# A change to a kernel

A Trainium2 kernel in Tile. Each change is traced through the code before it is run; then its result is given, and at the end why.

## The inputs

From the reference program:

~~~python
D_MODEL = 1024
BATCH = 1
SEQ = 512
DEPTH = 2
HEAD_DIM = 64
D_MIX = D_MODEL
N_HEADS_FOX = D_MIX // (2 * HEAD_DIM)
N_HEADS_DIL = D_MIX // (2 * HEAD_DIM)
D_FOX = N_HEADS_FOX * HEAD_DIM
D_DIL = N_HEADS_DIL * HEAD_DIM
N_IN = 4 * D_FOX + N_HEADS_FOX + 4 * D_DIL
PLE_DIM = 256
ROPE_THETA = 500000.0
ROPE_DIM = HEAD_DIM // 4
DILATED_PATTERNS = ((128, 1), (512, 4), (2048, 16))
BLOCK = 128
EPS = 1e-6
NEG = -1e30
FORGET_BIAS_INIT = 3.0
kernel_name = "fox_dilated_hybrid_heads"
_drawn_inputs = setup_inputs
def setup_inputs(seed: int = 0) -> dict:
    key = jax.random.key(seed)
    ks = jax.random.split(key, 12)
    f32 = jnp.float32
    x = jax.random.normal(ks[0], (BATCH, SEQ, D_MODEL), f32)
    p = jax.random.normal(ks[1], (DEPTH, BATCH, SEQ, PLE_DIM), f32)
    positions = jnp.broadcast_to(jnp.arange(SEQ, dtype=jnp.int32), (BATCH, SEQ))
    norm_g = 1.0 + 0.05 * jax.random.normal(ks[2], (DEPTH, D_MODEL), f32)
    w_in = jax.random.normal(ks[3], (DEPTH, D_MODEL, N_IN), f32) * D_MODEL ** -0.5
    b_f = FORGET_BIAS_INIT + 0.1 * jax.random.normal(ks[4], (DEPTH, N_HEADS_FOX), f32)
    qk_norm_g = 1.0 + 0.05 * jax.random.normal(ks[5], (DEPTH, 4, HEAD_DIM), f32)
    w_out = jax.random.normal(ks[6], (DEPTH, D_MIX, D_MODEL), f32) * D_MIX ** -0.5
    w_ple = jax.random.normal(ks[7], (DEPTH, PLE_DIM, D_MODEL), f32) * PLE_DIM ** -0.5
    ple_norm_g = 1.0 + 0.05 * jax.random.normal(ks[8], (DEPTH, D_MODEL), f32)
    w_ple_gate = jax.random.normal(ks[9], (DEPTH, D_MODEL, D_MODEL), f32) * D_MODEL ** -0.5
    return {"x": x, "p": p, "positions": positions, "norm_g": norm_g, "w_in": w_in,
            "b_f": b_f, "qk_norm_g": qk_norm_g, "w_out": w_out, "w_ple": w_ple,
            "ple_norm_g": ple_norm_g, "w_ple_gate": w_ple_gate}
def setup_inputs(seed=0):
    import zlib
    import numpy as np
    out = dict(_drawn_inputs(seed))
    spreads = {}
    factors = {'norm_g': 3.386, 'b_f': 57.072, 'qk_norm_g': 5.062, 'ple_norm_g': 15.858}
    for name, (base, spread) in spreads.items():
        noise = np.random.default_rng([zlib.crc32(name.encode()), seed]).standard_normal(out[name].shape)
        drawn = base * np.exp(spread * noise) if base else spread * noise
        out[name] = __import__('jax').numpy.asarray(drawn.astype(out[name].dtype))
    for name, factor in factors.items():
        out[name] = (out[name] * factor).astype(out[name].dtype)
    return out
~~~

## The kernel

This version passes the check below. Parts that the changes do not touch are left out, as marked.

~~~python
import math
from contextlib import ExitStack
import numpy as np
import concourse.bass as bass
import concourse.tile as tile
from concourse import mybir
F32 = mybir.dt.float32
F32R = mybir.dt.float32r
I32 = mybir.dt.int32
AF = mybir.ActivationFunctionType
ALU = mybir.AluOpType
AX = mybir.AxisListType
PSUM = bass.MemoryType.PSUM
P = 128
S = 512
D = 1024
DEPTH = 2
NK = D // P
NT = S // P
NPAIR = 8
NDIL = 4
# ... lines 22 to 26 left out
SLOT = 3 * QW0
# ... lines 28 to 32 left out
C2S, C3A, C3B, CG = 5, 1, 7, 5
LATE = 0
PA, PB, PC = 0, 1, 2
# ... lines 36 to 39 left out
    for _ in range(5):
# ... lines 41 to 47 left out
def constants():
    i = np.arange(P)[:, None]
    j = np.arange(P)[None, :]
    ident = (i == j).astype(np.float32)
    causal = np.where(j <= i, 0.0, BIG)
    mf = np.concatenate([np.zeros((P, 3 * P)), causal], axis=1)
    blocks = []
# ... lines 55 to 66 left out
class Weights:
    def __init__(self, nc, wp, rp, specs):
        self.nc, self.wp, self.rp, self.specs = nc, wp, rp, specs
        self.n_dma = self.n_conv = 0
        self.raw = {}
        self.tiles = {}
        self.own = {}
        self.at = (0, 0)
        self.by_slice = 0
        self.slots = []
        self.freed = set()
    def load(self):
# ... lines 79 to 81 left out
        name, src = self.specs[i]
        n = src.shape[1] * src.shape[2]
        r = self.rp.tile([P, SLOT], F32, tag="raw", name="raw")
        self.nc.sync.dma_start(r[:, :n].rearrange("p (a b) -> p a b", a=src.shape[1]), src)
        self.raw[i] = (r, n)
        self.n_dma += 1
        return True
    def slice_load(self):
        i, k = self.at
        name, src = self.specs[i]
# ... lines 92 to 94 left out
            self.raw[i] = (self.rp.tile([P, SLOT], F32, tag="raw", name="raw"), n)
            self.n_dma = i + 1
        self.nc.sync.dma_start(self.raw[i][0][:, k * m:(k + 1) * m], src[:, k, :])
        self.at = (i, k + 1) if k + 1 < src.shape[1] else (i + 1, 0)
    def slice_conv(self):
        i, k = self.n_conv, self.by_slice
        name, src = self.specs[i]
# ... lines 102 to 105 left out
        hi, lo = self.cur
# ... lines 107 to 112 left out
    def slot(self, name, a, n):
        hi = self.wp.tile([P, SLOT], F32R, tag="whi", name="whi")
        lo = self.wp.tile([P, SLOT], F32R, tag="wlo", name="wlo")
        self.tiles[name] = (hi[:, :n].rearrange("p (a b) -> p a b", a=a),
                            lo[:, :n].rearrange("p (a b) -> p a b", a=a))
        self.slots.append(name)
        return hi, lo
    def split(self, hi, lo, r):
        eng = self.nc.gpsimd if self.n_conv in ON_POOL else self.nc.vector
        self.nc.scalar.activation(hi, r, AF.Copy)
        eng.tensor_tensor(lo, r, hi.bitcast(F32), op=ALU.subtract)
# ... lines 124 to 130 left out
    def pump(self, count=1):
        for _ in range(count):
            if not self.ready():
                return
            self.conv()
    def conv(self):
# ... lines 137 to 140 left out
        name, src = self.specs[i]
        r, n = self.raw.pop(i)
        a = src.shape[1]
        if name in self.own:
            for k, (hi, lo) in enumerate(zip(*self.own[name])):
                self.split(hi, lo, r[:, k * n // a:(k + 1) * n // a])
        else:
            hi, lo = self.slot(name, a, n)
            self.split(hi[:, :n], lo[:, :n], r[:, :n])
        self.n_conv += 1
        while self.load():
            pass
    def get(self, name):
        while name not in self.tiles:
            assert self.ready(), name
            self.conv()
        return self.tiles[name]
    def done(self, name):
        self.freed.add(name)
def trunk(tc, ap):
    nc = tc.nc
    V, A, G, T = nc.vector, nc.scalar, nc.gpsimd, nc.tensor
    ctx = ExitStack()
    with ctx:
        cp = ctx.enter_context(tc.tile_pool(name="cp", bufs=1))
        wp = ctx.enter_context(tc.tile_pool(name="wp", bufs=NSLOT))
        rp = ctx.enter_context(tc.tile_pool(name="rp", bufs=NRAW))
        zp = ctx.enter_context(tc.tile_pool(name="zp", bufs=5))
# ... lines 169 to 179 stand in the diff
                src = ap["wq0"][l] if p == 0 else ap["wq"][l, p - 1]
                for s, (k0, k1) in enumerate(((0, 3), (3, 6), (6, 8))):
                    specs.append((("q", l, p, s), src[:, k0:k1, :]))
                specs.append((("g", l, p), ap["wg"][l, p]))
            for d in range(NK):
                specs.append((("o", l, d), ap["wo"][l, d]))
            specs.append((("pt", l), ap["pT"][l]))
            for d in range(NK):
                if d % 4 == 0:
                    specs.append((("p", l, d // 4), ap["wple"][l, d // 4]))
                specs.append((("pg", l, d), ap["wpg"][l, d]))
        W = Weights(nc, wp, rp, specs)
        X = [cp.tile([P, NK, S], F32R, name=f"X{i}") for i in range(2)]
        Y = [cp.tile([P, NK, S], F32R, name=f"Y{i}") for i in range(2)]
        U = [cp.tile([P, S], F32, name=f"U{i}") for i in range(NK)]
        cst = cp.tile([P, NCST], F32, name="cst")
        ident = cst[:, 0:P]
        mask_fox = cst[:, P:P + S]
        mask_dil = cst[:, P + S:P + 2 * S]
        tri = cp.tile([P, 5 * P], F32R, name="tri")
        lf = cp.tile([P, NT, 40], F32R, name="lf")
        invf = cp.tile([P, 8], F32, name="invf")
        gn = cp.tile([P, DEPTH, NK], F32, name="gn")
        gp = cp.tile([P, DEPTH, NK], F32, name="gp")
        gq = cp.tile([P, DEPTH, 4], F32, name="gq")
        gr = cp.tile([P, DEPTH, 2, 16], F32, name="gr")
        bf = cp.tile([P, DEPTH, 8], F32, name="bf")
        posi = cp.tile([P, NT], I32, name="posi")
        cosT = cp.tile([P, NT, 8], F32, name="cosT")
        sinT = cp.tile([P, NT, 8], F32, name="sinT")
        nsinT = cp.tile([P, NT, 8], F32, name="nsinT")
        Cg = cp.tile([P, NT, 4, 16], F32, name="Cg")
        Sg = cp.tile([P, NT, 4, 16], F32, name="Sg")
        mhalf = cp.tile([P, 1], F32, name="mhalf")
        ones1 = cp.tile([P, 1], F32, name="ones1")
        acc = cp.tile([P, S], F32, name="acc")
        Rh = cp.tile([P, S], F32, name="Rh")
# ... lines 217 to 224 stand in the diff
        C2 = cp.tile([40, S], F32R, name="C2")
        fx = cp.tile([P, NT, 8], F32, name="fx")
        hs = dp.tile([NK, P, S], F32, name="hs")
        ang = cp.tile([P, NT, 8], F32, name="ang")
        quarter = cp.tile([P, 1], F32, name="quarter")
        def rope_angles():
            pf = sp.tile([P, NT], F32, tag="pf", name="pf", bufs=1)
            G.tensor_copy(pf, posi)
            G.tensor_tensor(ang, pf[:, :, None].to_broadcast([P, NT, 8]),
                            invf[:, None, :].to_broadcast([P, NT, 8]), op=ALU.mult)
            magic = 1.5 * 2.0 ** 23
            two_pi = float(np.float32(2.0 * math.pi))
            kk, pr = sinT, cosT
            for parts in (two_pi_parts(), (two_pi, 2.0 * math.pi - two_pi)):
                G.tensor_scalar(kk, ang, 1.0 / (2.0 * math.pi), magic, op0=ALU.mult, op1=ALU.add)
                G.tensor_scalar(kk, kk, magic, 1.0, op0=ALU.subtract, op1=ALU.mult)
                for c in parts:
                    G.tensor_scalar(pr, kk, c, 1.0, op0=ALU.mult, op1=ALU.mult)
                    G.tensor_tensor(ang, ang, pr, op=ALU.subtract)
            G.tensor_scalar(ang, ang, PI_SAFE, -PI_SAFE, op0=ALU.min, op1=ALU.max)
            G.memset(quarter, HALF_PI)
        xs = ap["xT"]
        warm = QQ[0]
        V.memset(ones1, 0.0)
        V.memset(warm.bitcast(F32), 0.0)
        wps = ptile(psM, "psM")
        A.activation(mhalf, ones1, AF.Exp)
        for i in range(WARM):
            T.matmul(wps, warm[:, :P], warm, start=True, stop=True)
        A.dma_start(gn, ap["gn"])
        A.dma_start(posi, ap["pos"])
        for d in range(NK):
            nc.sync.dma_start(U[d], xs[d])
            if d < 6:
                W.slice_load()
        for i, v in enumerate(INV_FREQ):
            G.memset(invf[:, i:i + 1], v)
# ... lines 262 to 276 stand in the diff
            for l in range(DEPTH):
                a = ap["qkg"]
                nc.sync.dma_start(gr[:, l], bass.AP(tensor=a.tensor, offset=a.offset + (l * 4 + 2) * HD,
                                              ap=[[0, P], [HD, 2], [1, 16]]))
                a = ap["bf"]
                nc.sync.dma_start(bf[:, l], bass.AP(tensor=a.tensor, offset=a.offset + l * 8,
                                              ap=[[0, P], [1, 8]]))
        def scale_columns():
            V.scalar_tensor_tensor(tri[:, P:2 * P], mask_fox[:, 3 * P:], 1.0, ident, op0=ALU.min,
                                   op1=ALU.add)
            for l in range(DEPTH):
                for kind in (2, 3):
                    for b in (0, 64):
                        V.memset(gq[b:b + 16, l, kind:kind + 1], 1.0)
                for kind in (0, 2):
                    V.tensor_scalar(gq[:, l, kind:kind + 1], gq[:, l, kind:kind + 1], -0.125, None,
                                    op0=ALU.mult)
        def rope_base(after):
            with tc.issue_after(after.ins):
                A.activation(sinT, ang, AF.Sin)
                A.activation(cosT, ang, AF.Abs)
                A.activation(cosT, cosT, AF.Sin, scale=-1.0, bias=quarter)
            V.tensor_scalar(nsinT, sinT, -1.0, None, op0=ALU.mult)
        def rope_tables(l):
            for kind in range(2):
                for half in range(2):
                    def out(tab):
                        return tab[:, :, kind * 2:kind * 2 + 2, half * 8:half * 8 + 8]
                    def b(t8):
                        return t8[:, :, None, :].to_broadcast([P, NT, 2, 8])
                    def g(h):
                        return gr[:, l, kind, h * 8:h * 8 + 8][:, None, None, :].to_broadcast(
                            [P, NT, 2, 8])
                    V.tensor_tensor(out(Cg), b(cosT), g(half), op=ALU.mult)
                    V.tensor_tensor(out(Sg), b(nsinT if half == 0 else sinT), g(1 - half),
                                    op=ALU.mult)
        def square_acc(h, d, E=V):
            if d == 0:
                A.activation(acc, h, AF.Square)
            else:
                sq = tp.tile([P, S], F32, tag="sqh", name="sqh")
                done = A.activation(sq, h, AF.Square)
                E.tensor_tensor(acc, acc, sq, op=ALU.add)
                return done
        def split_gh(dst, h, g, d):
            hi, lo = dst
            A.activation(hi[:, d], h, AF.Copy, scale=g)
            V.scalar_tensor_tensor(lo[:, d], h, g, hi[:, d].bitcast(F32), op0=ALU.mult,
                                   op1=ALU.subtract)
        def finish_stats(pool, tag):
            ps = ptile(pool, tag)
            for t in range(NT):
                T.matmul(ps[:, t:t + 1], acc[:, t * P:(t + 1) * P], ones1, start=True, stop=True)
            m = sp.tile([P, NT], F32, tag="m", name="m")
            r = sp.tile([P, NT], F32, tag="r", name="r")
            E = sp.tile([P, NT], F32, tag="E", name="E")
            rh = sp.tile([P, NT], F32, tag="rh", name="rh")
            V.tensor_scalar(m, ps[:, :NT], 1.0 / D, EPS, op0=ALU.mult, op1=ALU.add)
            G.tensor_tensor(r, m, mhalf.to_broadcast([P, NT]), op=ALU.pow)
            V.tensor_scalar(E, m, EPS, None, op0=ALU.mult)
            V.tensor_scalar(rh, r, 0.5, None, op0=ALU.mult)
            return r, E, rh
        def replicate(rh, pool, tag):
            ps = ptile(pool, tag)
            for t in range(NT):
                T.matmul(ps[:, t * P:(t + 1) * P], rh[:, t:t + 1].to_broadcast([P, P]), ident,
                         start=True, stop=True)
            A.activation(Rh, ps, AF.Copy)
        def mm3(out, lh, ll, rh_, rl, first, last):
            T.matmul(out, lh, rh_, start=first, stop=False)
            T.matmul(out, lh, rl, start=False, stop=False)
            T.matmul(out, ll, rh_, start=False, stop=last)
        def proj(l, p, t, u, ps, k0, k1):
            w = QW0 if p == 0 else QW
            for k in range(k0, k1):
                s, kk = min(k // 3, 2), k - 3 * min(k // 3, 2)
                wh, wl = W.get(("q", l, p, s))
                tk = slice(t * P, (t + 1) * P)
                mm3(ps[:, :w], u[0][:, k, tk], u[1][:, k, tk], wh[:, kk, :], wl[:, kk, :],
                    k == 0, k == NK - 1)
                if t == NT - 1 and k in (2, 5, 7):
                    W.done(("q", l, p, s))
        def evac_proj_a(l, p, t, ps, st):
# ... lines 360 to 363 left out
            V.tensor_scalar(ms, ms, 1.0 / HD, st["E"][:, t:t + 1], op0=ALU.mult, op1=ALU.add)
            f = sp.tile([P, 4], F32, tag="f", name="f")
            G.tensor_tensor(f, ms, mhalf.to_broadcast([P, 4]), op=ALU.pow)
            if p == 0:
                V.scalar_tensor_tensor(fx[:, t], ps[:, QW:QW0], st["r"][:, t:t + 1], bf[:, l],
                                       op0=ALU.mult, op1=ALU.add)
            v2 = V2[p % 2]
            vps = ps[:, 2 * P:QW].rearrange("p (h d) -> p h d", h=2)
            A.activation(v2[:, t, :, 0:HD], vps, AF.Copy, scale=st["r"][:, t:t + 1])
            V.scalar_tensor_tensor(v2[:, t, :, HD:P], vps, st["r"][:, t:t + 1],
                                   v2[:, t, :, 0:HD].bitcast(F32), op0=ALU.mult, op1=ALU.subtract)
            return f
        def evac_proj_b(l, p, t, ps, f):
            z = zp.tile([P, 4, HD], F32, tag="z", name="z")
            V.tensor_tensor(z, ps[:, :2 * P].rearrange("p (h d) -> p h d", h=4),
                            f[:, :, None].to_broadcast([P, 4, HD]), op=ALU.mult)
            if p < NDIL:
                E = V if t == NT - 1 or p == 0 else G
                tm = sp.tile([P, 4, 16], F32, tag="tm", name="tm", bufs=1)
                E.tensor_tensor(tm[:, :, 0:8], z[:, :, 8:16], Sg[:, t, :, 0:8], op=ALU.mult)
                E.tensor_tensor(tm[:, :, 8:16], z[:, :, 0:8], Sg[:, t, :, 8:16], op=ALU.mult)
                E.tensor_tensor(z[:, :, 0:16], z[:, :, 0:16], Cg[:, t], op=ALU.mult)
                E.tensor_tensor(z[:, :, 0:16], z[:, :, 0:16], tm, op=ALU.add)
            return z
        def gate_mm(l, p, u, ps, k0, k1):
            wh, wl = W.get(("g", l, p))
            for k in range(k0, k1):
                mm3(ps, wh[:, k, :], wl[:, k, :], u[0][:, k], u[1][:, k], k == 0, k == NK - 1)
            if k1 == NK:
                W.done(("g", l, p))
        def gate_evac(p, ps):
            gt = U[5 + p % 2]
            th = tp.tile([P, S], F32, tag="sqh", name="sqh")
            V.tensor_tensor(gt, ps, Rh, op=ALU.mult)
            A.activation(th, gt, AF.Tanh)
            V.scalar_tensor_tensor(gt, th, 1.0, gt, op0=ALU.add, op1=ALU.mult)
        def log_forget(l):
            t = [sp.tile([P, NT, 8], F32, tag=f"lf{i}", name=f"lf{i}", bufs=1) for i in range(4)]
            y, w, lw, e = t
            V.tensor_scalar(y, fx, -1.0, None, op0=ALU.mult)
            V.tensor_tensor(y, y, fx, op=ALU.max)
            A.activation(y, y, AF.Exp, scale=-1.0)
            V.tensor_scalar(w, y, 1.0, None, op0=ALU.add)
            A.activation(lw, w, AF.Ln)
            V.tensor_scalar(e, w, 1.0, None, op0=ALU.subtract)
            V.tensor_tensor(e, y, e, op=ALU.subtract)
            V.reciprocal(w, w)
            V.tensor_tensor(e, e, w, op=ALU.mult)
            V.tensor_tensor(lw, lw, e, op=ALU.add)
            V.scalar_tensor_tensor(fx, fx, 0.0, lw, op0=ALU.min, op1=ALU.subtract)
        def cumulate():
            ps = ptile(psM, "psM")
            A.activation(lf[:, :, 0:8], fx, AF.Copy)
            V.tensor_tensor(lf[:, :, 32:40], fx, lf[:, :, 0:8].bitcast(F32), op=ALU.subtract)
            for t in range(NT):
                n = max(NT - t, 2) * P
                T.matmul(ps[0:40, S - n:], lf[:, t], tri[:, P:P + n] if t < 3 else tri[:, :n],
                         start=(t == 0), stop=(t == NT - 1))
            c = tp.tile([8, S], F32, tag="ob", name="c")
            A.activation(c, ps[32:40], AF.Copy)
# ... lines 424 to 456 stand in the diff
            if qt == 2:
                return U[3 * j + 1][:, :384]
# ... lines 459 to 506 stand in the diff
                    q0 = min(kt, 2)
                    if kt < 3:
                        rhs = PT[i][:, KOFF[kt]:KOFF[kt] + NT - kt]
                    else:
                        rhs = PT[i][:, 0::10]
                    T.matmul(ps[:, q0 * P:], v2[:, kt, j], rhs, start=(kt == 0 and i == 0),
                             stop=(kt == NT - 1 and i == 1))
            b = slice(64 * j, 64 * j + 64)
            tm = tp.tile([HD, S], F32, tag="ob", name="ob")
            A.activation(tm, ps[64:128], AF.Copy)
            V.tensor_tensor(U[7][b], ps[0:64], tm, op=ALU.add)
            E = V if a == NPAIR - 1 else G
            E.tensor_tensor(U[7][b], U[7][b], U[5 + a % 2][b], op=ALU.mult)
        def att_o(a, dst):
            A.activation(dst[0][:, a], U[7], AF.Copy)
# ... lines 522 to 528 stand in the diff
            if d == 2:
                W.slice_load()
                W.slice_load()
                small_loads()
            tail = square_acc(U[d], d)
            if d == NK - 1:
                while W.load():
                    pass
                W.pump(PZ)
                stats0 = finish_stats(psS, "psS")
                rope_base(tail)
                rope_tables(0)
            for t in range(NT):
                proj(0, 0, t, gh, first[t], d, d + 1)
        for l in range(DEPTH):
            u = gh
            st = {}
            zs = {}
            cur = {}
            def pj(p, t, k0=0, k1=NK):
                if k0 == 0:
                    cur[t] = ptile(psA, "psA")
                proj(l, p, t, u, cur[t], k0, k1)
# ... lines 552 to 673 stand in the diff
                W.pump()
            nxt = Y if gh is X else X
            gps = {}
            pps = {}
            def pgate(d, k0, k1, c=slice(0, S)):
                if d not in gps:
                    gps[d] = ptile(psA, "psA")
                wh, wl = W.get(("pg", l, d))
                for k in range(k0, k1):
                    mm3(gps[d][:, c], wh[:, k, :], wl[:, k, :], pg[0][:, k, c], pg[1][:, k, c],
                        k == 0, k == NK - 1)
                if k1 == NK and c.stop == S:
                    W.done(("pg", l, d))
            def gated(d, c):
                th = tp.tile([P, S], F32, tag="sqh", name="sqh")
                V.tensor_tensor(th[:, c], gps[d][:, c], Rh[:, c], op=ALU.mult)
                A.activation(th[:, c], th[:, c], AF.Tanh)
                V.scalar_tensor_tensor(th[:, c], th[:, c], 1.0, pps[d][:, c], op0=ALU.add,
                                       op1=ALU.mult)
# ... lines 693 to 699 stand in the diff
                    mm3(pps[d], wh[:, k, c], wl[:, k, c], QQ[k], KK[k], k == 0, k == 1)
                if d % 4 == 3:
                    W.done(("p", l, d // 4))
            for d in range(NK):
                if d == 0:
                    ple(0)
                    pgate(0, 0, NK - 1)
                    ple(1)
                    pgate(1, 0, NK - 1)
                    pgate(0, NK - 1, NK)
                    _, _, rh = finish_stats(psM, "psM")
                    pgate(1, NK - 1, NK)
                    ple(2)
                    replicate(rh, psM, "psM")
                elif d > 1:
                    if d > 2:
                        ple(d)
                    if l < DEPTH - 1 or d < NK - 1:
                        pgate(d, 0, NK)
                if l < DEPTH - 1:
                    gated(d, slice(0, S))
                    nc.sync.dma_start(hs[d], U[d])
                    split_gh(nxt, U[d], gn[:, l + 1, d:d + 1], d)
                    square_acc(U[d], d)
                elif d < NK - 1:
                    gated(d, slice(0, S))
                    nc.sync.dma_start(ap["out"][d], U[d])
                else:
                    for c in (slice(0, 256), slice(256, S)):
# ... lines 729 to 731 left out
                W.pump()
            gh, oo = nxt, pg
def layout(inputs):
    f = {k: np.asarray(v) for k, v in inputs.items()}
    c = np.ascontiguousarray
    w = f["w_in"].reshape(DEPTH, NK, P, -1)
    w = w.transpose(0, 2, 1, 3)
    offs = {"q": (0, 2056), "k": (512, 2568), "v": (1024, 3080), "g": (1536, 3592)}
    def cols(kind, p):
        o = offs[kind][1] + p * P if p < NDIL else offs[kind][0] + (p - NDIL) * P
        return w[..., o:o + P]
    wq = [np.concatenate([cols("q", p), cols("k", p), cols("v", p)], axis=-1) for p in range(NPAIR)]
    wq0 = np.concatenate([wq[0], w[..., 2048:2056]], axis=-1)
    def tiles(a):
# ... lines 746 to 748 left out
    return {
        "xT": c(f["x"].reshape(S, D).T.reshape(NK, P, S)),
        "pT": c(f["p"].reshape(DEPTH, S, 2, P).transpose(0, 3, 2, 1)),
        "pos": c(f["positions"].reshape(NT, P).T),
        "gn": c(f["norm_g"].reshape(DEPTH, NK, P).transpose(2, 0, 1)),
        "gp": c(f["ple_norm_g"].reshape(DEPTH, NK, P).transpose(2, 0, 1)),
        "gq": c(np.concatenate([g, g], axis=-1).transpose(2, 0, 1)),
# ... lines 756 to 782 left out
~~~

## The check

Each version is built for the chip and then run in the instruction-level simulator with its race detector on. The run must end, and the outputs must be finite and agree with the reference within bounds. A version can fail by a data race, a semaphore race, a deadlock, NaN or inf, wrong values, a read of memory that it has not written, or a refusal by the build. The simulator fills memory that was never written with NaN and refuses most reads of bytes that still belong to an earlier tile. Tile gives a tile its slot at its first write; tiles of one tag take their slots in the order in which the code first writes them, while other ready work may be reordered; a deadlock over slots is found when the kernel is built. The race detector takes semaphore waits and drains, with what follows from them, as order. Queue order serves between TensorE's matmuls and transposes, except in the row-tile case below; on another engine it does not order a compute instruction's write after an earlier compute instruction's read, whatever the distance. It also counts as data races, when nothing orders them, two engines on one PSUM bank and 32-partition quadrant, reads included; two matmuls from different row tiles of one tiling mode into one bank and quadrant; and two Pool instructions in which different Q7 cores both read or both write the same 16 partitions, the cores being counted from each operand's start partition. A wait on an engine's compute instruction covers its earlier compute instructions. Most reads of SBUF or PSUM bytes last written under another tensor's name are refused, padding included.

## Change 1, to the kernel above

~~~diff
--- before.py
+++ after.py
@@ -169,11 +169,15 @@
         tp = ctx.enter_context(tc.tile_pool(name="tp", bufs=2))
         sp = ctx.enter_context(tc.tile_pool(name="sp", bufs=4))
         psA = ctx.enter_context(tc.tile_pool(name="psA", bufs=2, space=PSUM))
-        psM = ctx.enter_context(tc.tile_pool(name="psM", bufs=2, space=PSUM))
-        psS = ctx.enter_context(tc.tile_pool(name="psS", bufs=4, space=PSUM))
+        psM = ctx.enter_context(tc.tile_pool(name="psM", bufs=1, space=PSUM))
+        psS = ctx.enter_context(tc.tile_pool(name="psS", bufs=2, space=PSUM))
         dp = ctx.enter_context(tc.tile_pool(name="dp", bufs=1, space=bass.MemoryType.DRAM))
         def ptile(pool, tag):
-            return pool.tile([P, S], F32, tag=tag, name=tag)
+            if pool is psA:
+                return pool.tile([P, S], F32, tag=tag, name=tag)
+            return wide(pool, tag)[:, 0]
+        def wide(pool, tag):
+            return pool.tile([P, 2, S], F32, tag=tag, name=tag)
         specs = []
         for l in range(DEPTH):
             for p in range(NPAIR):
@@ -217,8 +221,7 @@
         V2 = [cp.tile([P, NT, 2, P], F32R, name=f"V2{i}") for i in range(2)]
         QQ = [cp.tile([P, S], F32R, name=f"QQ{i}") for i in range(2)]
         KK = [cp.tile([P, S], F32R, name=f"KK{i}") for i in range(2)]
-        KL = [cp.tile([P, S], F32R, name=f"KL{i}") for i in range(2)]
-        QA = [cp.tile([P, S], F32R, name=f"QA{i}") for i in range(2)]
+        CB = cp.tile([P, S], F32R, name="CB")
         PT = [cp.tile([P, 11, P], F32R, name=f"PT{i}") for i in range(2)]
         for l in range(DEPTH):
             W.own[("pt", l)] = (QQ, KK)
@@ -262,15 +265,12 @@
         rope_angles()
         V.memset(mhalf, -0.5)
         V.memset(ones1, 1.0)
+        G.memset(CB.bitcast(F32), 0.0)
         for j in range(2):
-            G.memset(KL[j].bitcast(F32), 0.0)
-            G.memset(QA[j].bitcast(F32), 0.0)
             G.memset(PT[j][:, 0].bitcast(F32), 0.0)
         G.memset(tri[:, 0:P].bitcast(F32), 0.0)
         G.memset(tri[:, 2 * P:].bitcast(F32), 1.0)
         G.memset(lf.bitcast(F32), 0.0)
-        G.memset(QA[0][64:66].bitcast(F32), 1.0)
-        G.memset(QA[1][0:2].bitcast(F32), 1.0)
         def small_loads():
             for dst, name in ((cst, "cst"), (gp, "gp"), (gq, "gq")):
                 nc.sync.dma_start(dst, ap[name])
@@ -424,33 +424,39 @@
             V.tensor_tensor(c, ps[0:8], c, op=ALU.add)
             A.activation(C2[0:8], c, AF.Copy)
             V.tensor_tensor(C2[32:40], c, C2[0:8].bitcast(F32), op=ALU.subtract)
+        HALF = (slice(0, 64), slice(64, P))
         def bias_rows(a):
-            for j, row in ((0, 64), (1, 0)):
+            for j in range(2):
                 h = 2 * (a - NDIL) + j
                 for i in range(2):
-                    A.dma_start(KL[j][row + i:row + i + 1].bitcast(F32),
+                    A.dma_start(CB[64 * j + i:64 * j + i + 1].bitcast(F32),
                                 C2[32 * i + h:32 * i + h + 1].bitcast(F32))
-        def att_qk(l, a, z):
+        def flip(dst, src):
+            for h in range(2):
+                T.transpose(dst[:, h], src[HALF[h]], ident[HALF[h], HALF[h]])
+        def att_z(z):
+            ps = wide(psM, "psM")
+            for t in range(NT):
+                for c in (0, 2):
+                    o = (c // 2 * NT + t) * 64
+                    flip(ps[:, :, o:o + 64], z[t][:, c:c + 2].rearrange("p h d -> p (h d)"))
+            return ps
+        def att_qk(l, a, ps):
             kinds = (2, 3) if a < NDIL else (0, 1)
-            pq, pk = ptile(psM, "psM"), ptile(psM, "psM")
-            for dst, c in ((pq, 0), (pk, 2)):
-                for t in range(NT):
-                    T.transpose(dst[:, t * P:(t + 1) * P],
-                                z[t][:, c:c + 2].rearrange("p h d -> p (h d)"), ident)
-            for j in range(2):
-                b = slice(64 * j, 64 * j + 64)
-                o = slice(64 * (1 - j), 64 * (1 - j) + 64)
-                sq_, sk = gq[b, l, kinds[0]:kinds[0] + 1], gq[b, l, kinds[1]:kinds[1] + 1]
-                A.activation(QQ[j][b], pq[b], AF.Copy, scale=sq_)
-                A.activation(KK[j][b], pk[b], AF.Copy, scale=sk)
-                A.activation(KK[j][o], KK[j][b].bitcast(F32), AF.Copy)
-                V.scalar_tensor_tensor(QQ[j][o], pq[b], sq_, QQ[j][b].bitcast(F32), op0=ALU.mult,
+            g = gq[:, l, kinds[0]:kinds[0] + 1]
+            src = ps[:, :, :256].rearrange("p h (t c) -> p h t c", t=NT)
+            hi, lo = (x.rearrange("p (t h c) -> p h t c", h=2, t=NT) for x in QQ)
+            A.activation(hi, src, AF.Copy, scale=g)
+            for h in range(2):
+                V.scalar_tensor_tensor(lo[:, h], src[:, h], g, hi[:, h].bitcast(F32), op0=ALU.mult,
                                        op1=ALU.subtract)
-                V.scalar_tensor_tensor(KL[j][b], pk[b], sk, KK[j][b].bitcast(F32), op0=ALU.mult,
-                                       op1=ALU.subtract)
-                if a >= NDIL:
-                    G.tensor_scalar(QA[j][b], QQ[j][b].bitcast(F32), 1.0, 1.0, op0=ALU.mult,
-                                    op1=ALU.mult)
+            g = gq[:, l, kinds[1]:kinds[1] + 1]
+            src = ps[:, :, 256:]
+            hi, lo = (x.rearrange("p (h c) -> p h c", h=2) for x in KK)
+            A.activation(hi, src, AF.Copy, scale=g)
+            V.scalar_tensor_tensor(lo, src, g, hi.bitcast(F32), op0=ALU.mult, op1=ALU.subtract)
+        def keys(x, j, nt):
+            return x.rearrange("p (h t c) -> p t h c", h=2, t=NT)[HALF[j], :nt]
         def pseg(j, qt):
             if qt == 3:
                 return U[3 * j][:, :]
@@ -459,48 +465,60 @@
             if qt == 1:
                 return U[2][:, 256 * j:256 * j + 256]
             return U[3 * j + 1][:, 384:512]
-        def att_s(a, j):
-            q2 = QQ[j] if a < NDIL else QA[j]
-            mask = mask_dil if a < NDIL else mask_fox
+        def att_s(a):
+            fox = a >= NDIL
+            mask = mask_fox if fox else mask_dil
+            low = tri[:, 2 * P:3 * P]
+            banks = [wide(psS, "psS") for _ in range(2)]
+            pm = wide(psM, "psM")
             tiles = {}
             for qt in (3, 2, 1, 0):
                 n = (qt + 1) * P
-                if qt != 0:
-                    bank = ptile(psS, "psS")
-                ps = bank[:, 256:512] if qt == 0 else bank[:, :n]
-                tiles[qt] = ps
-                nn = max(n, 256)
-                qs = slice(qt * P, (qt + 1) * P)
-                T.matmul(ps, QQ[j][:, qs], KK[j][:, :nn], start=True, stop=False)
-                T.matmul(ps, q2[:, qs], KL[j][:, :nn], start=False, stop=True)
+                nt = max(qt + 1, 2)
+                for j in range(2):
+                    tiles[(j, qt)] = (pm[:, j, 256:], pm[:, j, :256], banks[j][:, 1, :384],
+                                      banks[j][:, 0])[qt]
+                for i, (x, y) in enumerate(((0, 0), (0, 1), (1, 0), (2, 2))[:4 if fox else 3]):
+                    for j in range(2):
+                        if x == 2:
+                            lhs, rhs = low[HALF[j]], CB[HALF[j], :nt * P]
+                        else:
+                            lhs = QQ[x][HALF[j], qt * P:(qt + 1) * P]
+                            rhs = keys(KK[y], j, nt)
+                        T.matmul(tiles[(j, qt)], lhs, rhs, start=i == 0, stop=i == 2 + fox)
             for qt in (3, 2, 1, 0):
                 n = (qt + 1) * P
-                seg = pseg(j, qt)
-                mx = sp.tile([P, 1], F32, tag="mx", name="mx", bufs=8)
-                sm = sp.tile([P, 1], F32, tag="sm", name="sm", bufs=8)
-                V.tensor_tensor_reduce(seg, tiles[qt][:, :n], mask[:, S - n:], 1.0, 3e38, ALU.add,
-                                       ALU.min, mx)
-                A.activation(seg, seg, AF.Exp, bias=mx, scale=-1.0, accum_out=sm)
-                V.reciprocal(sm, sm)
-                G.tensor_scalar(seg, seg, sm, 1.0, op0=ALU.mult, op1=ALU.mult)
+                for j in range(2):
+                    seg = pseg(j, qt)
+                    mx = sp.tile([P, 1], F32, tag="mx", name="mx", bufs=8)
+                    sm = sp.tile([P, 1], F32, tag="sm", name="sm", bufs=8)
+                    V.tensor_tensor_reduce(seg, tiles[(j, qt)][:, :n], mask[:, S - n:], 1.0, 3e38,
+                                           ALU.add, ALU.min, mx)
+                    A.activation(seg, seg, AF.Exp, bias=mx, scale=-1.0, accum_out=sm)
+                    V.reciprocal(sm, sm)
+                    G.tensor_scalar(seg, seg, sm, 1.0, op0=ALU.mult, op1=ALU.mult)
         KOFF = (1, 5, 8, 10)
-        def att_tp(j):
-            banks = [ptile(psS, "psS") for _ in range(3)]
-            for kt in range(NT):
-                for qt in range(kt, NT):
-                    if kt < 3:
-                        dst = banks[kt][:, (qt - kt) * P:(qt - kt + 1) * P]
-                    else:
-                        dst = banks[2][:, 2 * P:3 * P]
-                    T.transpose(dst, pseg(j, qt)[:, kt * P:(kt + 1) * P], ident)
-            for kt, n in ((0, 4), (1, 3), (2, 3)):
-                src = banks[kt][:, :n * P]
-                hi = PT[0][:, KOFF[kt]:KOFF[kt] + n].rearrange("p a b -> p (a b)")
-                lo = PT[1][:, KOFF[kt]:KOFF[kt] + n].rearrange("p a b -> p (a b)")
+        def att_tp(last):
+            banks = [wide(psS, "psS") for _ in range(2)]
+            b0 = ptile(psM, "psM") if last else ptile(psA, "psA")
+            blocks = [[pseg(j, qt)[:, kt * P:(kt + 1) * P] for kt in range(NT)
+                       for qt in range(kt, NT)] for j in range(2)]
+            for j in range(2):
+                for i in range(2):
+                    T.transpose(b0[:, (2 * j + i) * P:(2 * j + i + 1) * P], blocks[j][i], ident)
+            for j in range(2):
+                for i in range(8):
+                    flip(banks[j][:, :, i * 64:i * 64 + 64], blocks[j][i + 2])
+            return [(b0[:, 2 * j * P:2 * (j + 1) * P].rearrange("p (a b) -> p a b", a=2),
+                     banks[j].rearrange("p h (a c) -> p h a c", a=8)) for j in range(2)]
+        def att_pt(banks):
+            whole, half = banks
+            h2 = [x[:, 3:11].rearrange("p a (h c) -> p h a c", h=2) for x in PT]
+            w2 = [x[:, 1:3] for x in PT]
+            for src, (hi, lo) in ((whole, w2), (half, h2)):
                 A.activation(hi, src, AF.Copy)
                 V.tensor_tensor(lo, src, hi.bitcast(F32), op=ALU.subtract)
-        def att_pv(a, j):
-            ps = ptile(psM, "psM")
+        def att_pv(a, j, ps):
             v2 = V2[a % 2]
             for i in range(2):
                 for kt in range(NT):
@@ -522,7 +540,10 @@
             V.tensor_tensor(dst[1][:, a], U[7], dst[0][:, a].bitcast(F32), op=ALU.subtract)
         gh, oo = X, Y
         stats0 = None
-        first = [ptile(psA, "psA") for _ in range(2)] + [ptile(psM, "psM") for _ in range(2)]
+        def four():
+            pm = wide(psM, "psM")
+            return [ptile(psA, "psA") for _ in range(2)] + [pm[:, i] for i in range(2)]
+        first = four()
         for d in range(NK):
             split_gh(gh, U[d], gn[:, 0, d:d + 1], d)
             W.slice_conv()
@@ -552,122 +573,129 @@
             def ev(p, t):
                 f = evac_proj_a(l, p, t, cur[t], st)
                 zs[(p, t)] = evac_proj_b(l, p, t, cur[t], f)
-            for p in range(NPAIR + 1):
-                a = p - 1
-                last = p == NPAIR
-                if p == 0:
-                    if l > 0:
-                        first = [ptile(pl, n) for pl, n in ((psA, "psA"), (psM, "psM"))
-                                 for _ in range(2)]
-                        for t in range(NT):
-                            proj(l, 0, t, u, first[t], 0, NK - 1)
-                        stats0 = finish_stats(psS, "psS")
-                        for t in range(NT):
-                            proj(l, 0, t, u, first[t], NK - 1, NK)
-                    st["r"], st["E"], rh = stats0
-                    W.pump(PA)
-                    W.pump(PB)
-                    for t in range(NT):
-                        cur[t] = first[t]
-                        ev(p, t)
-                        if t == 1:
-                            W.pump(PC)
-                    gps = ptile(psS, "psS")
-                    gate_mm(l, p, u, gps, 0, NK)
-                    replicate(rh, psS, "psS")
-                    if l == 0:
-                        scale_columns()
-                    gate_evac(p, gps)
-                    W.pump(2)
-                    continue
-                dps = {}
-                def part(d, k0, k1, pool=psA):
-                    if k0 == 0:
-                        dps[d] = ptile(pool, "psA" if pool is psA else "psS")
-                    wh, wl = W.get(("o", l, d))
-                    for k in range(k0, k1):
-                        mm3(dps[d], wh[:, k, :], wl[:, k, :], oo[0][:, k], oo[1][:, k], k == 0,
-                            k == NK - 1)
-                    if k1 == NK:
-                        W.done(("o", l, d))
-                if not last:
-                    if p == 2:
-                        log_forget(l)
-                    if p == 6 and l + 1 < DEPTH:
-                        rope_tables(l + 1)
-                    pj(p, 0)
-                    if p == 4:
-                        cumulate()
-                    if a == 0 and l > 0:
-                        V.memset(KL[0][64:66].bitcast(F32), 0.0)
-                        V.memset(KL[1][0:2].bitcast(F32), 0.0)
-                    if a >= NDIL:
-                        bias_rows(a)
+            dps = {}
+            def part(d, k0, k1, ps=None):
+                if k0 == 0:
+                    dps[d] = ptile(psA, "psA") if ps is None else ps
+                wh, wl = W.get(("o", l, d))
+                for k in range(k0, k1):
+                    mm3(dps[d], wh[:, k, :], wl[:, k, :], oo[0][:, k], oo[1][:, k], k == 0,
+                        k == NK - 1)
+                if k1 == NK:
+                    W.done(("o", l, d))
+            def zt(p):
+                return [zs[(p, t)] for t in range(NT)]
+            if l > 0:
+                first = four()
+                for t in range(NT):
+                    proj(l, 0, t, u, first[t], 0, NK - 1)
+                stats0 = finish_stats(psS, "psS")
+                for t in range(NT):
+                    proj(l, 0, t, u, first[t], NK - 1, NK)
+            st["r"], st["E"], rh = stats0
+            W.pump(PA)
+            W.pump(PB)
+            for t in range(NT):
+                cur[t] = first[t]
+                ev(0, t)
+                if t == 1:
+                    W.pump(PC)
+            gps = ptile(psS, "psS")
+            gate_mm(l, 0, u, gps, 0, NK)
+            replicate(rh, psS, "psS")
+            if l == 0:
+                scale_columns()
+            gate_evac(0, gps)
+            W.pump(2)
+            pj(1, 0)
+            W.pump()
+            ev(1, 0)
+            pqk = att_z(zt(0))
+            att_qk(l, 0, pqk)
+            tpb = None
+            for p in range(1, NPAIR):
+                a, b = p - 1, p - 2
+                if p == 3:
+                    log_forget(l)
+                if p == 7 and l + 1 < DEPTH:
+                    rope_tables(l + 1)
+                if p > 1:
+                    gate_mm(l, a, u, gps, CG, NK)
+                    att_pt(tpb[0])
+                    gate_evac(a, gps)
+                    att_qk(l, a, pqk)
+                    pv = wide(psM, "psM")
+                    att_pv(b, 0, pv[:, 0])
+                    pj(p, 0, 0, 4)
+                    att_pt(tpb[1])
                     W.pump()
+                    att_pv(b, 1, pv[:, 1])
+                    pj(p, 0, 4, NK)
                     ev(p, 0)
-                    if p > LATE:
-                        att_qk(l, a, [zs[(a, t)] for t in range(NT)])
+                    att_o(b, oo)
+                if p == 5:
+                    cumulate()
+                if a >= NDIL:
+                    bias_rows(a)
+                if p == 1:
                     pj(p, 1)
                     ev(p, 1)
-                    if p == LATE:
-                        att_qk(l, a, [zs[(a, t)] for t in range(NT)])
-                        pj(p, 2, 0, 4)
-                    att_s(a, 0)
-                    if p > LATE:
-                        pj(p, 2, 0, C2S)
-                        att_s(a, 1)
-                    pj(p, 2, C2S if p > LATE else 4, NK)
-                    if p == LATE:
-                        att_s(a, 1)
-                    ev(p, 2)
-                    pj(p, 3, 0, C3A)
-                    att_tp(0)
-                    pj(p, 3, C3A, C3B)
-                    W.pump()
-                    att_pv(a, 0)
-                    att_tp(1)
-                    pj(p, 3, C3B, NK)
-                    ev(p, 3)
-                    W.pump()
-                    if p < NPAIR - 1:
-                        gps = ptile(psA, "psA")
-                        gate_mm(l, p, u, gps, 0, CG)
-                        att_pv(a, 1)
-                        gate_mm(l, p, u, gps, CG, NK)
-                        att_o(a, oo)
-                        gate_evac(p, gps)
-                        W.pump()
-                    else:
-                        att_pv(a, 1)
-                        att_o(a, oo)
-                else:
-                    bias_rows(a)
-                    gps = ptile(psA, "psA")
-                    gate_mm(l, p - 1, u, gps, 0, NK)
-                    W.pump()
-                    att_qk(l, a, [zs[(a, t)] for t in range(NT)])
-                    gate_evac(p - 1, gps)
-                    part(0, 0, 3)
-                    W.pump()
-                    att_s(a, 0)
-                    part(0, 3, 7)
-                    att_s(a, 1)
-                    part(1, 0, 2)
-                    W.pump()
-                    att_tp(0)
-                    part(1, 2, 4)
-                    att_pv(a, 0)
-                    att_tp(1)
-                    part(1, 4, 7)
-                    att_pv(a, 1)
-                    part(2, 0, 7, psS)
-                    att_o(a, oo)
+                att_s(a)
+                if p > 1:
+                    pj(p, 1)
+                    ev(p, 1)
+                pj(p, 2)
+                ev(p, 2)
+                pj(p, 3, 0, 6)
+                W.pump()
+                pj(p, 3, 6, NK)
+                ev(p, 3)
+                W.pump()
+                gps = ptile(psA, "psA")
+                gate_mm(l, p, u, gps, 0, CG)
+                W.pump()
+                tpb = att_tp(False)
+                pqk = att_z(zt(p))
+            a, b = NPAIR - 1, NPAIR - 2
+            gate_mm(l, a, u, gps, CG, NK)
+            att_pt(tpb[0])
+            gate_evac(a, gps)
+            att_qk(l, a, pqk)
+            bias_rows(a)
+            pv = wide(psM, "psM")
+            att_pv(b, 0, pv[:, 0])
+            W.pump()
+            part(0, 0, 3)
+            att_pt(tpb[1])
+            W.pump()
+            att_pv(b, 1, pv[:, 1])
+            part(0, 3, 6)
+            att_o(b, oo)
+            att_s(a)
+            W.pump()
+            part(1, 0, 6)
+            part(0, 6, 7)
+            W.pump()
+            part(1, 6, 7)
+            tpb = att_tp(True)
+            att_pt(tpb[0])
+            tail = wide(psS, "psS")
+            part(2, 0, 3, tail[:, 0])
+            pv = wide(psM, "psM")
+            att_pv(a, 0, pv[:, 0])
+            att_pt(tpb[1])
+            part(2, 3, 7, tail[:, 0])
+            att_pv(a, 1, pv[:, 1])
+            part(3, 0, 4, tail[:, 1])
+            att_o(a, oo)
             src = xs if l == 0 else hs
             for d in range(NK):
                 nc.sync.dma_start(U[d], src[d])
             pg = X if gh is X else Y
             for d in range(NK):
-                part(d, 7 if d < 3 else 0, NK, (psA, psS)[d % 3 == 2])
+                if d == 5:
+                    tail = wide(psS, "psS")
+                part(d, 7 if d < 3 else 4 if d == 3 else 0, NK, tail[:, 0] if d == 5 else None)
                 V.tensor_tensor(U[d], U[d], dps[d], op=ALU.add)
                 split_gh(pg, U[d], gp[:, l, d:d + 1], d)
                 square_acc(U[d], d)
@@ -693,7 +721,8 @@
                 V.scalar_tensor_tensor(U[d][:, c], th[:, c], 0.5, U[d][:, c], op0=ALU.mult,
                                        op1=ALU.add)
             def ple(d):
-                pps[d] = ptile(psS, "psS")
+                if d % 2 == 0:
+                    pps[d], pps[d + 1] = (x for x in wide(psS, "psS").rearrange("p h c -> h p c"))
                 wh, wl = W.get(("p", l, d // 4))
                 for k in range(2):
                     c = slice((d % 4) * P, (d % 4 + 1) * P)
~~~

### Trace

1. Hunks in order.
- Pools: `psM` goes from 2 one-bank slots to 1 two-bank slot, and `psS` from 4 one-bank to 2 two-bank. `ptile` on either returns bank 0 of a `wide` tile.
- Constants: `KL` and `QA` go; `CB` [128, 512] F32R arrives.
- Memsets: `CB` is zeroed; the ones rows of `QA` go.
- Attention front: `bias_rows` writes `CB` rows 0, 1, 64, 65. `flip`, `att_z` and the new `att_qk` put query hi/lo in `QQ[0]`/`QQ[1]` and key hi/lo in `KK[0]`/`KK[1]`.
- Attention back: `att_s` uses 64-row matmuls for both heads; `att_tp(last)` takes two `psS` tiles and one `b0`; `att_pt` fills `PT`; `att_pv` is handed its bank.
- `four()`: two `psA` tiles and both halves of one `psM` tile.
- Main loop: `att_pt`/`att_pv` of a pair move one trip later, followed by a new tail with `part`.
- Output and `ple`: pairs of `d` share one wide `psS` tile.

2. Space. PSUM is 2 + 1·2 + 2·2 = 8 banks, the same 8 as before (2 + 2 + 4). SBUF loses four [128, 512] tiles and gains one. This closes.

3. Are the new transposes safe across row tiles? `T.transpose(dst[:, h], src[HALF[h]], ident[HALF[h], HALF[h]])` reads 64 partitions at 0 or 64 and writes [128, 64] in bank `h` of a wide tile. Row tile 0 writes only bank 0 and row tile 1 only bank 1. In `att_s`, head `j` is the row tile, and its destinations are `pm[:, j, ...]` and `banks[j]`, so no bank takes both row tiles within a tile's life. Between lives, `psS` slots pass through the reads by `V.tensor_tensor_reduce`, or by `att_pt`, which order both sides. This closes.

4. Are the values right? In `att_z`, column `t*64 + c` of bank `h` is query token `t*128 + h*64 + c`; the keys sit at 256 + t·64. `QQ` is written through `"p (t h c) -> p h t c"`, natural order. `KK` is stored (h t c), and `keys` reads it as (t h c), natural again. The products (0,0), (0,1), (1,0) are hi·hi, hi·lo, lo·hi. The fourth multiplies `tri[:, 2P:3P]`, set to 1.0, with `CB`, whose only nonzero rows are the two bias rows of each half. `stop` falls on i = 2 or i = 3, the last trip of each list. Groups for qt = 1 and qt = 0 share a bank, but the first is finished before the second's `start` clears bits; the Trainium skill's PSUM page says the data is left alone. This closes.

5. `PT` order. `blocks[j]` lists kt 0 with 4 blocks, then 3, 2, 1: ten blocks going to `PT` 1..10, matching `KOFF = (1, 5, 8, 10)`. Blocks 0, 1 come whole from `b0`, blocks 2..9 from `banks[j]` split by `h`. Block 0 of `PT` is still zeroed for `PT[i][:, 0::10]`. Operands of `V.tensor_tensor` have one PSUM input and one SBUF input, which is legal. This closes.

6. Buffers across the delayed loop. `att_pv(b)` with b = p−2 reads `V2[b % 2]`, the tile that `ev(p, 0)` rewrites; `att_pv(b, 1, ...)` precedes `ev(p, 0)` in code. The gate of a = p−1 goes to `U[5 + a % 2]` while b's gate is in the other. `att_tp` reads the `U` segments before the next `att_s` writes them. These close.

7. Slots in the middle trip, p = 3. On entry `psA` holds `gps` (pair 2) and `b0` (pair 1); `psM` holds `pqk`; `psS` holds the two `banks`. `gate_mm(l, a, u, gps, CG, NK)` and `gate_evac` finish `gps`. `att_qk` finishes `pqk`, so `pv` gets the `psM` slot. `att_pv(b, 0, pv[:, 0])` reads `PT`. `pj(p, 0, 0, 4)` needs a `psA` slot; `b0` is still wanted by `att_pt(tpb[1])`, but the slot of `gps` is free. Then `att_pt(tpb[1])` releases `b0` and `banks[1]`. `att_s` takes both `psS` slots and `psM` after the last reads of `pv`. No cycle here. First trip p = 1: `psS` is taken by `att_s` after the two tiles of the gate and `replicate` are read; `att_tp(False)` then takes `psS` twice and one `psA` slot beside `gps`. This closes too.

8. Does the tail keep the same property? `att_tp(True)` differs: `b0 = ptile(psM, "psM") if last else ptile(psA, "psA")`. So `b0` occupies the only `psM` slot. Both heads live in that tile: columns 0..255 for j = 0 and 256..511 for j = 1, by `b0[:, 2 * j * P:2 * (j + 1) * P]`.

The lines then run:
`att_pt(tpb[0])`
`tail = wide(psS, "psS")` with `part(2, 0, 3, tail[:, 0])`
`pv = wide(psM, "psM")`
`att_pv(a, 0, pv[:, 0])`
`att_pt(tpb[1])`.

`tail` can take the slot of `banks[0]`, which `att_pt(tpb[0])` has finished. `pv` is first written in `att_pv(a, 0, pv[:, 0])` and needs the one slot of tag `psM`. That slot belongs to `b0` until its last reader, the `A.activation(hi, src, AF.Copy)` and `V.tensor_tensor(lo, src, ...)` of `att_pt(tpb[1])` with `src` = columns 256..511.

9. Could the reader in `att_pt(tpb[1])` be moved ahead and free the slot? It writes `hi` = `PT[0][:, 1:3]`, and `PT` is a single pair of tiles in `cp`, shared by both heads. `att_pv(a, 0, ...)` reads those blocks through `rhs = PT[i][:, KOFF[kt]:KOFF[kt] + NT - kt]` (kt = 0 covers 1..4). The overwrite for j = 1 must wait for the j = 0 matmuls. Those matmuls write `pv`, which waits for `b0`, which waits for that overwrite's read. The cycle is:
`att_pv(a, 0)` → slot of `b0` → `att_pt(tpb[1])` → `PT` read by `att_pv(a, 0)`.
No reordering breaks it, since the write-after-read on `PT` and the slot count of 1 are both fixed.

10. Remaining places. `part(3, 0, 4, tail[:, 1])` uses the second bank of `tail`, its own accumulation group. In the output loop, d = 5 takes another wide tile, and `ple` takes one per pair; gates sit in the two `psA` slots. `ple` unpacks a rearranged view by iteration over its leading `h` axis; whether the builder allows that is not shown by the printed lines. The weight-slot logic in `ready` is left out, so its order cannot be followed. Neither bears on the cycle in step 9.

11. Weighing. Row tiles, values, `PT` layout and middle-trip slots close. The tail of layer 0 holds a cycle that is certain on every schedule: one `psM` slot, `b0` kept by head 1's copy, and `pv` needed by head 0's product before that copy may overwrite `PT`. The middle trips escape it because `b0` is there in `psA`. The forecast is a deadlock over slots, found when the kernel is built.

Verdict before the run: it deadlocks (chance of passing: 3 in 100).

### Result

The version deadlocked.

~~~text
DeadlockException: Deadlock detected!
Tile whi_3535 (needed by I-3537, InstActivation from kernel.py::122) is waiting for a slot of tag 'whi' (without tag= or offset=, a tile's tag is its name) of pool 'wp' (bufs=5); all of that tag's slots are held by whi_2894, whi_3115, whi_3138, whi_3160, whi_3261.
Tile raw_3539 (needed by I-3540, InstDMACopy from kernel.py::85) is waiting for a slot of tag 'raw' (without tag= or offset=, a tile's tag is its name) of pool 'rp' (bufs=3); all of that tag's slots are held by raw_3142, raw_3164, raw_3265.
Tile psA_3595 (needed by I-3596, InstMatmult from kernel.py::346) is waiting for a slot of tag 'psA' (without tag= or offset=, a tile's tag is its name) of pool 'psA' (bufs=2); all of that tag's slots are held by psA_3267, psA_3387.
Tile psM_3465 (needed by I-3466, InstMatmult from kernel.py::530) is waiting for a slot of tag 'psM' (without tag= or offset=, a tile's tag is its name) of pool 'psM' (bufs=1); all of that tag's slots are held by psM_3414.
If the tiles on a line above must be live at the same time, raise bufs= for their tag or give some of them another tag.
  line 807, in kernel: with _tile.TileContext(nc) as tc:
~~~

## Trying a fix

Steps 8 and 9 found this fault: `psM_3465`, wanted by I-3466 in `att_pv`, is `pv`, and `psM_3414` is `b0` in the one `psM` slot. Head 0's product needs a bank outside `psM`; the idle half of `tail` supplies one.

~~~diff
--- before.py
+++ after.py
@@ -682,10 +682,10 @@
             tail = wide(psS, "psS")
             part(2, 0, 3, tail[:, 0])
-            pv = wide(psM, "psM")
-            att_pv(a, 0, pv[:, 0])
+            att_pv(a, 0, tail[:, 1])
             att_pt(tpb[1])
             part(2, 3, 7, tail[:, 0])
-            att_pv(a, 1, pv[:, 1])
-            part(3, 0, 4, tail[:, 1])
+            pv = wide(psM, "psM")
+            att_pv(a, 1, pv[:, 0])
+            part(3, 0, 4, pv[:, 1])
             att_o(a, oo)
             src = xs if l == 0 else hs
~~~

Head 0's product now waits only for `banks[0]`, so `att_pt(tpb[1])` can overwrite `PT` and free `b0` before `pv` is first written. `dps[3]` keeps `psM` until its addition, ahead of `finish_stats(psM, "psM")`; at d = 5 the slot of `banks[1]` is free. Bank counts stay the same. The values and races of the new row-tile code, hidden so far by the build's refusal, remain the main risk. Chance of passing: 77 in 100.

The patched version passed the check.

The run confirms that the patch cures the fault for the check; the patched version was not run on a chip. The cause says head 0's product "needs a bank outside `psM`"; by the printed lines the second bank of `b0`'s own wide tile was unused and would serve too. The forecast's "waits only for `banks[0]`" is false: the product also reads `PT` and `V2`. Given up: `part(3, 0, 4, pv[:, 1])` now waits for `b0`'s slot.

## Why change 1 failed

The deciding rule is that a tile takes its slot at its first write, and a slot is given on after the last use of its previous tile. With `bufs=1` a tile's last use must therefore not wait, directly or through other tiles, for the next tile's first write.

Before the change, `att_tp(j)` took its banks for one head at a time from `psS` with four slots, and `att_pv` took its bank from `psM` with two, so no copy into `PT` read the slot that the earlier product needed.

On a chip. The build stops while the instructions are being ordered, so no program exists and nothing reaches a chip.

The trace in hindsight. Step 9 decided it, on step 8's slot count. Recounted: ten blocks, `PT` 1 to 10; kt = 0 reads 1 to 4; eight PSUM banks before and after.

Step 1 is loose on the output: in change 1 only `d` = 2 and 3 share a wide `psS` tile there, and `d` = 5 takes one and uses its first bank alone.

Step 10's doubt about unpacking the rearranged view in `ple` is settled by the patched version, which keeps that line unchanged and builds. The weight-slot order, which step 10 left open because `ready` is left out, also holds in the patched version. The message does not name the layer, but both layers run these lines, layer 0 first, and tiles of one tag are first written in code order, so the `psM` tile that it reports as waiting is layer 0's.

To carry over. When a change cuts a tag to n slots, check on every path, a special tail included, whether the last use of a tile waits for the first write of the tile n places later in that tag; a shared buffer such as `PT` can close the cycle.
